# A change to a kernel

A Trainium2 kernel in raw Bass. Each change is traced through the code before it is run; then its result is given, and at the end why.

## The inputs

From the reference program:

~~~python
D_MODEL = 1024
BATCH = 1
SEQ = 512
DEPTH = 2
A_HEADS = 4
A_DK = 64
A_DV = 64
B_HEADS = 8
B_GROUPS = 2
B_HPG = B_HEADS // B_GROUPS
B_DH = 64
C_HEADS = 4
C_DH = 64
MIX_WIDTH = A_HEADS * A_DV + B_HEADS * B_DH + C_HEADS * C_DH
D_FF = 4 * D_MODEL
ROPE_THETA = 500000.0
ROT_DIM = B_DH // 4
EPS = 1e-6
NEG_BIG = -1e30
POS_BIG = 1e30
TINY = 1e-30
HGRN_CHUNK = 64
CMP_BLOCK = 32
CMP_STRIDE = 16
CMP_HIDDEN = 128
SEL_BLOCK = 64
SEL_TOPK = 16
WINDOW = 512
NSA_QBLOCK = 64
FOX_QBLOCK = 128
IN_SPLIT = (
    A_HEADS * A_DK, A_HEADS * A_DK, A_HEADS * A_DV, A_HEADS * A_DV,
    B_HEADS * B_DH,
    B_GROUPS * B_DH, B_GROUPS * B_DH,
    B_GROUPS * B_DH, B_GROUPS * B_DH,
    B_GROUPS * B_DH, B_GROUPS * B_DH,
    3 * B_HEADS,
    C_HEADS * C_DH, C_HEADS * C_DH, C_HEADS * C_DH, C_HEADS,
)
IN_WIDTH = sum(IN_SPLIT)
GRID_W = 64
Q_BLOCK = 128
A_HEAD_DIM = 64
A_ROT = A_HEAD_DIM // 4
A_Q = A_HEADS * 2 * A_HEAD_DIM
A_K = A_HEADS * 2 * A_HEAD_DIM
B_NOPE = 64
def setup_inputs(seed=0):
    out = dict(first_inputs(seed))
    for name, value in second_inputs(seed + 1).items():
        if name != "x":
            out[name + "_2"] = value
    return out
def setup_inputs(seed=0):
    import zlib
    import numpy as np
    out = dict(_drawn_inputs(seed))
    spreads = {}
    factors = {'hgrn_lb_logits': 2.873,
     'hgrn_onorm_g': 4.092,
     'nsa_qn_g': 8.0,
     'nsa_kn_g': 8.0,
     'nsa_cmp_pos': 5.445,
     'fox_qn_g': 5.579,
     'fox_kn_g': 6.067,
     'fox_fb': 27.41,
     'even_lam_q1_2': 7.242,
     'even_lam_k1_2': 8.0,
     'even_lam_q2_2': 8.0,
     'even_lam_k2_2': 6.391,
     'even_subln_g_2': 33.202,
     'even_q_norm_g_2': 8.0,
     'even_w_uq_2': 2.927,
     'even_kv_norm_g_2': 8.0,
     'odd_rel_bias_2': 43.86,
     'b_router_group_2': 6.918,
     'b_router_expert_2': 20.98}
    for name, (base, spread) in spreads.items():
        noise = np.random.default_rng([zlib.crc32(name.encode()), seed]).standard_normal(out[name].shape)
        drawn = base * np.exp(spread * noise) if base else spread * noise
        out[name] = jnp.asarray(drawn.astype(out[name].dtype))
    for name, factor in factors.items():
        out[name] = (out[name] * factor).astype(out[name].dtype)
    return out
~~~

## The kernel

This version passes the check below. Parts that the changes do not touch are left out, as marked.

~~~python
import math
from contextlib import ExitStack
import concourse.bass as bass
from concourse import mybir
F32 = mybir.dt.float32
F32R = mybir.dt.float32r
U32 = mybir.dt.uint32
ALU = mybir.AluOpType
ACT = mybir.ActivationFunctionType
AX = mybir.AxisListType
ADD, SUB, MUL, MAX, MIN = ALU.add, ALU.subtract, ALU.mult, ALU.max, ALU.min
NEG = -1e30
TINY = 1e-30
BOUND = 1e38
S, D = 512, 1024
# ... lines 16 to 29 left out
def constants():
# ... lines 31 to 43 left out
    for i in range(7):
        L = 1 << i
# ... lines 46 to 60 left out
    tok = 2 * (128 * np.arange(4)[None, :, None] + p[:, None, None]) + np.arange(2)[None, None, :]
# ... lines 62 to 76 left out
    def __init__(self, handle, step):
        self.h, self.step, self.n, self.at = handle, step, 0, {}
    def __call__(self, *key):
        self.n += self.step
        self.at[key] = self.n
        return self.h, self.step
class Sigs:
    def __init__(self, nc, ctx):
        self.nc, self.ctx, self.all = nc, ctx, {}
# ... lines 86 to 96 left out
    reciprocal = tensor_copy = memset = bn_stats = bn_aggr = max = max_index = tensor_single_scalar = _none
    tensor_tensor_reduce = dma_start = indirect_dma_start = copy_predicated = then_inc = _none
class Eng:
    def __init__(self, S, real):
        self.S, self.real, self.e, self.seen = S, real, Null(), {}
# ... lines 102 to 112 left out
    def wait_any(self, names, *key):
        if self.counting:
            return
        have = [n for n in names if key in self.S[n].at]
        assert have, (names, key)
        for n in have:
            self.wait_ge(n, *key)
    def then(self, name, inst, *key):
        key = key or ("step", self.S[name].n)
        inst.then_inc(*self.S[name](*key))
        self.wait_ge(name, *key)
    def wait_end(self, stage):
        if self.counting or stage is None:
            return
        for name, sig in self.S.all.items():
            if sig.step == 1 and sig.at["end", stage] > self.seen.get(name, 0):
                self.seen[name] = sig.at["end", stage]
                self.real.wait_ge(sig.h, self.seen[name])
def bc(ap, axis, n):
    a = ap.unsqueeze(axis)
    sh = list(a.shape)
    sh[axis] = n
    return a.broadcast_to(sh)
def lagged(n, *lags):
    for step in range(n + max(lags)):
        for ph, lag in enumerate(lags):
            if 0 <= step - lag < n:
                yield ph, step - lag
# ... lines 141 to 145 left out
class Kern:
    def __init__(self, nc, ctx, A, out, scr):
        self.nc, self.A, self.out, self.xd, self.yd, self.tab = nc, A, out, scr["xd"], scr["yd"], scr["tab"]
        self.total = 52900
        at = (nc.sbuf_base + 31) // 32 * 32
        ctx.enter_context(nc.sbuf_tensor("arena", [128, self.total], F32))
        self.mem = nc.alloc_sbuf_tensor_at("mem", [128, self.total], F32, offset=at)
        self.at, self.rounded = at, {}
        self.memu = ctx.enter_context(nc.sbuf_tensor("memu", [128, 160], U32))
        self.bank = [ctx.enter_context(nc.psum_tensor(f"ps{i}", [128, 512], F32)) for i in range(8)]
        self.osem = {n: ctx.enter_context(nc.semaphore("over_" + n)) for n in
                     ("idx", "w", "row", "gath", "turn", "xt", "up", "sig", "v", "down", "y", "out")}
        self.S = Sigs(nc, ctx)
        self.pe, self.dve, self.act = Eng(self.S, nc.tensor), Eng(self.S, nc.vector), Eng(self.S, nc.scalar)
        self.pool, self.sp = Eng(self.S, nc.gpsimd), Eng(self.S, nc.sync)
        self.top = self.pieces = 0
        self.layout()
    def m(self, off, n, parts=128, p0=0):
        assert off + n <= self.total, (off, n)
        return self.mem[p0:p0 + parts, off:off + n]
    def r(self, off, n):
        assert off + n <= self.total and n <= 4096, (off, n)
        if (off, n) not in self.rounded:
            self.rounded[off, n] = self.nc.alloc_sbuf_tensor_at(f"r{off}_{n}", [128, n], F32R,
                                                                offset=self.at + 4 * off)
        return self.rounded[off, n][:, :]
    def halves(self, off):
        return [self.r(off + 2048 * i, 2048).rearrange("p (k n) -> p k n", k=4) for i in range(2)]
    def block(self, off):
        hs = self.halves(off)
        return lambda kk: hs[kk // 4][:, kk % 4, :]
# ... lines 177 to 181 left out
    def layout(self):
        self.X = self.m(self.alloc(4096), 4096).rearrange("p (t n) -> p t n", t=4)
        self.HTo = self.alloc(4096)
        self.HT = self.m(self.HTo, 4096).rearrange("p (k n) -> p k n", k=8)
        self.slots = [self.alloc(4096) for _ in range(3)]
        self.spare = self.alloc(4096)
# ... lines 188 to 191 left out
        self.ident = const("ident")
# ... lines 193 to 205 left out
        A = self.A
# ... lines 207 to 227 left out
        self.L0 = self.top
# ... lines 229 to 233 left out
        self.chunks, self.where, self.before, self.freed = weight_chunks(self.A), {}, {}, {}
        held, order, at, even = {}, list(self.slots), 0, 0
# ... lines 236 to 265 left out
        sp = self.sp
# ... lines 267 to 286 left out
def dram_chunk(src, k, cols, parts=128):
    c0, n = cols
# ... lines 289 to 307 left out
        for half in range(2):
# ... lines 309 to 338 left out
    def __init__(self, K, name, prev):
        self.K, self.S, self.name, self.prev = K, K.S, name, prev.name if prev else None
        self.setup()
    def setup(self):
        pass
    def pe(self, pe):
        pass
    def act(self, act):
        pass
    def dve(self, dve):
        pass
    def pool(self, pool):
        pass
    def sp(self, sp):
        pass
# ... lines 354 to 356 left out
        K = self.K
# ... lines 358 to 365 left out
    def sp(self, sp):
        K, S = self.K, self.S
        for t in range(4):
            sp.e.dma_start(K.X[:, t, :], K.A["x"][0, 128 * t:128 * t + 128, :]).then_inc(*S["d_x"]("x"))
        for o, i in K.first_loads:
            sp.e.dma_start(o, i).then_inc(*S["d_c"]("c"))
        K.load_weights(-1)
    def pe(self, pe):
        pe.wait_ge("d_c", "c")
    def pool(self, pool):
        pool.wait_ge("d_c", "c")
    def act(self, act):
        K = self.K
# ... lines 379 to 384 left out
        K, S = self.K, self.S
# ... lines 386 to 407 left out
    def __init__(self, K, name, prev, lo, src=None, gain=None, scratch=0):
        self.lo, self.src, self.gain, self.scratch = lo, src, gain, scratch
        super().__init__(K, name, prev)
    def setup(self):
        K = self.K
# ... lines 413 to 417 left out
    def place(self, hs, u):
        return hs[u % 2][:, :, 128 * (u // 2):128 * (u // 2) + 128]
    def ps(self, u):
        return self.K.bank[4 + u % 4][:, :].rearrange("p (k n) -> p k n", k=4)
# ... lines 422 to 424 left out
        K, S = self.K, self.S
# ... lines 426 to 440 left out
        K, S = self.K, self.S
# ... lines 442 to 447 left out
                act.e.activation(self.place(self.hr, u), self.ps(u), ACT.Copy).then_inc(*S["nx_hi"](self.name, u))
# ... lines 449 to 471 left out
        K, S = self.K, self.S
# ... lines 473 to 480 left out
                                  self.ps(u)).then_inc(*S["nx_lo"](self.name, u))
# ... lines 482 to 506 left out
class Job:
    def __init__(self, mode, n, chunk, hi, lo, group, first=True, last=True, acts=None, dves=None):
        self.mode, self.n, self.chunk, self.hi, self.lo = mode, n, chunk, hi, lo
        self.group, self.first, self.last, self.acts, self.dves = group, first, last, acts, dves
# ... lines 511 to 513 left out
    def __init__(self, K, name, prev, jobs, entered=None):
        self.jobs, self.entered = jobs, entered or (prev.name if prev else None)
        super().__init__(K, name, prev)
    def setup(self):
        K = self.K
# ... lines 519 to 521 left out
        for i, (job, kk) in enumerate(self.plan):
# ... lines 523 to 525 left out
        K = self.K
        job, kk = self.plan[i]
# ... lines 528 to 533 left out
        S = self.S
        pe.wait_end(self.entered)
        for i, (job, kk) in enumerate(self.plan):
# ... lines 537 to 556 left out
        for i, (job, kk) in enumerate(self.plan):
# ... lines 558 to 565 left out
        job, kk = self.plan[i]
        w, wh, _ = self.piece(i)
# ... lines 568 to 575 left out
        for i, (job, kk) in enumerate(self.plan):
# ... lines 577 to 595 left out
    def sp(self, sp):
        K = self.K
        K.load_weights(K.names.index(self.jobs[-1].chunk))
def copies(dst, view=lambda ps: ps):
    def acts(act, st, job, j, ps):
        if j % 2 == 0:
            act.e.activation(dst(j), view(ps), ACT.Copy).then_inc(*st.S["dn_ev_a"](st.name, job.group, j))
    def dves(dve, st, job, j, ps):
        if j % 2:
            dve.e.tensor_copy(dst(j), view(ps)).then_inc(*st.S["dn_ev_v"](st.name, job.group, j))
    return {"acts": acts, "dves": dves}
def adds(K, n, alpha=None):
# ... lines 608 to 616 left out
    S, e = K.S, (act or dve).e
# ... lines 618 to 644 left out
        base = K.L0
# ... lines 646 to 649 left out
        self.V = self.PV[:, :, 540:1060].rearrange("p t (s d) -> p t s d", s=8)
# ... lines 651 to 664 left out
        self.SUM, self.mx = K.m(s + 48, 80), K.m(s + 128, 32).rearrange("p (t h) -> p t h", t=4)
# ... lines 666 to 672 left out
    def acts(act, st, job, j, ps):
        if j % 2 == 0:
            for c, n, dst, view in pieces:
                r = act.e.activation(dst(j), view(ps[:, c:c + n]), ACT.Copy)
            r.then_inc(*st.S["dn_ev_a"](st.name, job.group, j))
    def dves(dve, st, job, j, ps):
        if j % 2:
            for c, n, dst, view in pieces:
                r = dve.e.tensor_copy(dst(j), view(ps[:, c:c + n]))
            r.then_inc(*st.S["dn_ev_v"](st.name, job.group, j))
# ... lines 683 to 687 left out
class Mixer(Dense):
# ... lines 689 to 692 left out
        hi, lo = K.block(K.HTo), K.block(F.MIXo)
# ... lines 694 to 701 left out
        jobs = [Job("feat", 512, ("in", F.l, "gates"), hi, lo, 0, acts=self.gates_a)]
        self.group = {}
        for g, (c0, n) in enumerate(PROJ):
# ... lines 705 to 709 left out
        K, F = self.K, self.F
# ... lines 711 to 718 left out
        self.kc, self.sc, self.posb = K.m(s + 416, 128), K.m(s + 544, 256), [K.m(s + 800 + 8 * i, 1) for i in range(2)]
        self.hr = K.m(t, 256).rearrange("p (g i n) -> p g i n", g=2, i=4)
        self.kcd = K.m(t + 256, 256).rearrange("p (g n) -> p g n", g=2)
        K.frees(("cmp", F.l), "np_p", F.l, "hb", 1, 1)
    def sp(self, sp):
        K, S, l = self.K, self.S, self.F.l
        sp.wait_end(self.prev)
        sp.e.dma_start(self.w2, K.A["nsa_cmp_w2"][l].rearrange("w k n -> k w n")).then_inc(*S["d_cw2"](l))
        sp.e.dma_start(self.posr.rearrange("p (w n) -> p w n", w=2), K.A["nsa_cmp_pos"][l].rearrange("w p n -> p w n")).then_inc(*S["d_cpos"](l))
        K.load_weights(K.names.index(("cmp", l)))
# ... lines 729 to 739 left out
        S = self.S
        pe.wait_end(self.entered)
        for i, (job, kk) in enumerate(self.plan):
# ... lines 743 to 769 left out
        for i, (job, kk) in enumerate(self.plan):
# ... lines 771 to 799 left out
        for i, (job, kk) in enumerate(self.plan):
# ... lines 801 to 827 left out
        F, S = self.F, self.S
# ... lines 829 to 833 left out
        F, K, v = self.F, self.K, dve.e
        parts = [(F.KT[1][:, j, :], F.Ff[:, j, :], F.Kf[:, j, :], K.olb[:, F.l, j:j + 1], K.lb[:, F.l, j:j + 1])
                 for j in range(2)]
# ... lines 837 to 848 left out
        F, K, S, sid = self.F, self.K, self.S, self.name
# ... lines 850 to 874 left out
    def dve_masks(self, dve, lev):
        F, K, S, sid, v = self.F, self.K, self.S, self.name, dve.e
        for h in range(4):
# ... lines 878 to 882 left out
            else:
                L = 1 << (lev - 1)
# ... lines 885 to 891 left out
        F, K, S, sid = self.F, self.K, self.S, self.name
# ... lines 893 to 899 left out
        F, K, S, sid = self.F, self.K, self.S, self.name
        for lev, hh in ((8, h), (9, h), (9, 3)):
# ... lines 902 to 913 left out
    def dve_factors(self, dve, lev):
        F, S, sid, v = self.F, self.S, self.name, dve.e
        L = 1 << (lev - 1)
# ... lines 917 to 929 left out
    def pool(self, pool):
        F, S, sid, v = self.F, self.S, self.name, pool.e
# ... lines 932 to 935 left out
        for lev in range(1, 9):
            L = 1 << (lev - 1)
# ... lines 938 to 951 left out
        for _ in head_norm(self.K, act, None, "ho", (self.name,), *self.result()):
            yield
    def result(self):
        K, F = self.K, self.F
# ... lines 956 to 958 left out
        K, F, S, sid, v, g = self.K, self.F, self.S, self.name, dve.e, self.G
# ... lines 960 to 967 left out
        for _ in norm:
# ... lines 969 to 979 left out
        K, F = self.K, self.F
# ... lines 981 to 984 left out
        S, (x, sq, ss) = self.S, self.keys()
# ... lines 986 to 994 left out
        K, S, l, v, (x, sq, ss) = self.K, self.S, self.F.l, dve.e, self.keys()
# ... lines 996 to 1017 left out
        K, F = self.K, self.F
        t, c, n, gn, roped, _ = what
# ... lines 1020 to 1023 left out
        K, units, going = self.K, self.units(), []
# ... lines 1025 to 1043 left out
        K, F, S, l = self.K, self.F, self.S, self.F.l
# ... lines 1045 to 1086 left out
        K, F, S, l = self.K, self.F, self.S, self.F.l
# ... lines 1088 to 1108 left out
        K, F, S, l, v = self.K, self.F, self.S, self.F.l, dve.e
# ... lines 1110 to 1162 left out
        S, l, v = self.S, self.F.l, dve.e
# ... lines 1164 to 1176 left out
class Unit:
    def __init__(self, q, k, nk, mask, v, dv, group, col, first, last, ready=None):
        self.q, self.k, self.nk, self.mask, self.v, self.dv = q, k, nk, mask, v, dv
        self.group, self.col, self.first, self.last, self.ready = group, col, first, last, ready
class Attention(Stage):
    SB, TB, OB = (0, 1, 2), (3, 4), (5, 6, 7)
    def rings(self, off):
        K = self.K
        self.Sb, self.Eb, self.Tb, self.Mb = (
            [K.m(off + 512 * i, 512) for i in r] for r in (range(3), range(3, 7), range(7, 10), range(10, 12)))
# ... lines 1187 to 1192 left out
    def out(self, g):
        return self.K.bank[self.OB[g % len(self.OB)]]
    def pe_first(self, pe):
        pass
    def act_first(self, act):
        pass
    def dve_first(self, dve):
        pass
    def bias(self, dve, u):
        return self.units[u].mask
    def finish(self, dve, g):
        pass
    def pe_step(self, pe, u):
        pass
    def act_step(self, act, u):
        pass
# ... lines 1209 to 1285 left out
class Causal(Stage):
    UNITS, AHEAD = 20, 5
# ... lines 1288 to 1291 left out
    def __init__(self, K, name, prev, F, M):
        self.F, self.M = F, M
        super().__init__(K, name, prev)
# ... lines 1295 to 1377 left out
    def pe_turn(self, pe, key):
        bank, src = self.claim(pe, key), self.source(key)
        for t in range(4):
            r = pe.e.transpose(bank[:, 128 * t:128 * t + 128], src(t), self.K.ident)
        r.then_inc(*self.S["cz_turn"](self.name, *key))
# ... lines 1383 to 1749 left out
class Ffn(Dense):
    def __init__(self, K, name, prev, l, hlo):
# ... lines 1752 to 1757 left out
        jobs, g = [], 0
# ... lines 1759 to 1784 left out
    def relu_v(self, dve, st, job, j, ps):
        S, i, v = self.S, 16 * job.half + 4 * job.c + j, dve.e
        rb = self.R2[i % 4]
# ... lines 1788 to 1798 left out
class Norm(Stage):
    def __init__(self, K, name, prev, gains):
        self.gains = gains
        super().__init__(K, name, prev)
    def act(self, act):
# ... lines 1804 to 1808 left out
        for t in range(4):
            act.e.activation(K.X[:, t, :], K.X[:, t, :], ACT.Identity, bias=nb[:, t:t + 1],
                             scale=self.stats()[1][:, t, 1:2]).then_inc(*S["ln_a"](sid, t))
# ... lines 1812 to 1815 left out
    def dve(self, dve):
        K, S, sid, v = self.K, self.S, self.name, dve.e
        st, mv = self.stats()
# ... lines 1819 to 1840 left out
class Gains:
    def __init__(self, K, l, names, off):
        self.K, self.l, self.names = K, l, (names, l)
        self.gb, self.bb = K.m(off, 1024), K.m(off + 1024, 1024)
# ... lines 1845 to 1848 left out
class Out(Dense):
    def __init__(self, K, name, prev, chunk, lo, alpha=None, gains=None):
        self.loads = gains
        jobs = [Job("tok", 512, (*chunk, n), K.block(K.HTo), K.block(lo), n, **adds(K, n, alpha)) for n in range(2)]
        super().__init__(K, name, prev, jobs)
    def sp(self, sp):
        if self.loads:
            sp.wait_end(self.prev)
            self.loads.load(sp)
        super().sp(sp)
class Even:
    def __init__(self, K):
# ... lines 1861 to 1866 left out
        w0 = self.ro + Attention.SIZE
# ... lines 1868 to 1887 left out
class Diff(Attention):
    def __init__(self, K, name, prev, M):
        self.M = M
        super().__init__(K, name, prev)
    def setup(self):
# ... lines 1893 to 1901 left out
    def maps(self, u, m):
        t, h = divmod(u, 4)
        rows = slice(64 * m, 64 * m + 64)
        return self.M.QT[rows, h, 128 * t:128 * t + 128], self.M.KT[rows, h, :]
    def sp(self, sp):
        sp.wait_end(self.prev)
        for o, i in self.M.loads:
            sp.e.dma_start(o, i).then_inc(*self.S["d_even"]("even"))
    def pe_first(self, pe):
# ... lines 1911 to 1920 left out
    def act_first(self, act):
# ... lines 1922 to 1924 left out
        for k in range(8):
            t, q = divmod(k, 2)
            act.wait_ge("df_p", k)
            act.e.activation((M.QT, M.KT)[q][:, :, 128 * t:128 * t + 128],
                             K.bank[k % 4][:, :].rearrange("p (i n) -> p i n", i=4), ACT.Copy,
                             scale=(0.125, 1.0)[q]).then_inc(*S["df_a"](k))
# ... lines 1931 to 2000 left out
    def rows(self, t):
# ... lines 2002 to 2004 left out
    def dve(self, dve):
# ... lines 2006 to 2008 left out
        for ph, u in lagged(16, 0, 2, 6):
# ... lines 2010 to 2023 left out
            elif ph == 1:
                if u % 2:
# ... lines 2026 to 2028 left out
                    v.tensor_copy(self.Tb[u % 3], K.bank[self.TB[u % 2]][:, :]).then_inc(*S["at_ev_v"](sid, u))
            elif w.last:
                t = w.group
                dve.wait_ge("at_pv", sid, u)
# ... lines 2033 to 2035 left out
class MlaProj(Stage):
    def __init__(self, K, name, prev, M):
        self.M = M
        super().__init__(K, name, prev)
        K.frees(("mla",), "mp_p", "kv", 3, 1)
    def rows(self, t, i):
# ... lines 2042 to 2071 left out
    def act(self, act):
        K, M, S = self.K, self.M, self.S
        act.wait_end(self.prev)
        for t in range(4):
# ... lines 2076 to 2080 left out
            for i, (c0, n) in enumerate(((0, 512), (512, 256))):
                act.wait_ge("mp_p", "q", t, i)
                act.e.activation(M.UQ[:, t, c0:c0 + n], K.bank[1 + i][:, 0:n], ACT.Copy).then_inc(*S["mp_a"]("q", t, i))
            for i in range(2):
                act.wait_ge("mp_p", "kv", t, i)
                act.e.activation(M.UKV[:, t, 512 * i:512 * i + 512], K.bank[3 + i][:, :],
                                 ACT.Copy).then_inc(*S["mp_a"]("kv", t, i))
# ... lines 2088 to 2102 left out
    def sp(self, sp):
        self.K.load_weights(self.K.names.index(("mla",)))
class Mla(Attention):
    def __init__(self, K, name, prev, M, hg):
        self.M, self.hg = M, hg
        super().__init__(K, name, prev)
    def setup(self):
# ... lines 2110 to 2113 left out
        for t in range(4):
            for i in range(4):
                c0 = 128 * (4 * hg + i) + 64
                self.units.append(Unit(M.QT2[:, i, 128 * t:128 * t + 128], M.KT2[:, i, :], 512, None,
                                       lambda j, c0=c0: M.UKV[:, j, c0:c0 + 64], 64, t, 64 * i, i == 0, i == 3))
    def pe_first(self, pe):
        K, M, S, sid, hg = self.K, self.M, self.S, self.name, self.hg
        for t in range(4):
            pe.wait_ge("ml_v", sid, "kf", t)
            for q in range(2):
                if t >= 2:
                    pe.wait_ge("ml_a", sid, t - 2, q)
                for i in range(4):
                    src = M.UQ[:, t, 384 * hg + 96 * i:384 * hg + 96 * i + 96] if q == 0 else M.kf[:, 96 * i:96 * i + 96]
# ... lines 2128 to 2130 left out
    def act_first(self, act):
        K, M, S, sid = self.K, self.M, self.S, self.name
        for t in range(4):
            for q in range(2):
                act.wait_ge("ml_p", sid, t, q)
                act.e.activation((M.QT2, M.KT2)[q][:, :, 128 * t:128 * t + 128],
                                 K.bank[2 * (t % 2) + q][0:96, :].rearrange("p (i n) -> p i n", i=4), ACT.Copy,
                                 scale=(96.0 ** -0.5, 1.0)[q]).then_inc(*S["ml_a"](sid, t, q))
    def dve_first(self, dve):
        M, S, sid, hg, v = self.M, self.S, self.name, self.hg, dve.e
        kv = M.kf.rearrange("p (h d) -> p h d", h=4)
        for t in range(4):
            uk = M.UKV[:, t, 512 * hg:512 * hg + 512].rearrange("p (h d) -> p h d", h=4)
            if t:
                dve.wait_ge("ml_p", sid, t - 1, 1)
            v.tensor_copy(kv[:, :, 0:64], uk[:, :, 0:64]).then_inc(*S["ml_v"](sid, "kn", t))
            v.tensor_copy(kv[:, :, 64:96], bc(M.LC[:, t, 384:416], 1, 4)).then_inc(*S["ml_v"](sid, "kf", t))
    def finish(self, dve, t):
        v, c0 = dve.e, 512 + 256 * self.hg
        r = self.SUM[:, 4 * t:4 * t + 4]
        dve.then("at_f", v.reciprocal(r, r))
# ... lines 2152 to 2226 stand in the diff
        super().__init__(K, name, prev)
    def setup(self):
        K, o = self.K, self.K.L0
        self.wr = K.m(o, 288).rearrange("p (k n) -> p k n", k=8)
        self.rb, self.ei = K.m(o + 288, 36), K.m(o + 324, 32)
        self.lg = K.m(o + 400, 144).rearrange("p (t n) -> p t n", t=4)
        self.oh = K.m(o + 600, 256).rearrange("p (k t n) -> p k t n", k=2, t=4)
        self.gt = K.m(K.HTo + 3900, 8).rearrange("p (t k) -> p t k", t=4)
        self.idf = K.m(o + 924, 8)
# ... lines 2236 to 2238 left out
        def four(at, n):
            return K.m(q0 + at, 4 * n).rearrange("p (t n) -> p t n", t=4)
        self.gp, self.m8, self.ml, self.goh, self.ge, self.i8f = (
            four(*a) for a in ((0, 8), (32, 8), (64, 32), (192, 4), (208, 4), (224, 8)))
        self.a4, self.b4, self.c4 = (four(at, 1)[:, :, 0] for at in (256, 260, 264))
# ... lines 2244 to 2246 left out
    def sp(self, sp):
# ... lines 2248 to 2255 left out
        for t in range(4):
            sp.e.dma_start(K.xd[128 * t:128 * t + 128, :], K.X[:, t, :]).then_inc(*S["d_xd"](l))
# ... lines 2258 to 2284 left out
    def act(self, act):
        S, l = self.S, self.l
        act.wait_ge("rt_v", l, "ge")
        act.e.activation(self.ge, self.ge, ACT.Exp).then_inc(*S["rt_a"](l, "ge"))
        act.wait_ge("rt_v", l, "b4")
        act.e.activation(self.b4, self.b4, ACT.Exp).then_inc(*S["rt_a"](l, "b4"))
# ... lines 2291 to 2299 left out
    def dve(self, dve):
# ... lines 2301 to 2312 left out
        v.tensor_tensor(ge, lg[:, :, 0:4], bc(m8[:, :, 0], 2, 4), SUB).then_inc(*S["rt_v"](l, "ge"))
# ... lines 2314 to 2327 left out
        v.tensor_tensor(b4, m8[:, :, 1], m8[:, :, 0], SUB).then_inc(*S["rt_v"](l, "b4"))
# ... lines 2329 to 2353 left out
class Experts(Stage):
    RING = 4
    def __init__(self, K, name, prev, l, R):
        self.l, self.R = l, R
        super().__init__(K, name, prev)
    def setup(self):
# ... lines 2360 to 2377 left out
    def sp(self, sp):
        self.K.load_weights(self.K.names.index(("moe", self.l, NE - 1, 2)))
# ... lines 2380 to 2406 left out
    def turned(self, half):
        return self.K.bank[2 + half][:, :].rearrange("p (k n) -> p k n", k=4)
    def pe_turn(self, pe, e):
# ... lines 2410 to 2417 left out
    def pe_up(self, pe, e):
        K, S, l = self.K, self.S, self.l
        for i in range(8):
# ... lines 2421 to 2427 left out
            _, wh, wl = self.piece(e, i)
# ... lines 2429 to 2433 left out
    def pe_down(self, pe, e):
# ... lines 2435 to 2438 left out
        for i in range(8, 12):
            pe.wait_ge("ex_wl", l, e, i)
            _, wh, wl = self.piece(e, i)
            k = i - 8
            hh, hl = (a[:, 128 * k:128 * k + 128] for a in (self.HH, self.HL))
# ... lines 2444 to 2467 left out
    def act_high(self, act, n):
        _, e, i = self.turns[n]
# ... lines 2470 to 2472 left out
        w, wh, _ = self.piece(e, i)
# ... lines 2474 to 2513 left out
    def dve_low(self, dve, n):
        _, e, i = self.turns[n]
        dve.wait_ge("ex_wh", self.l, e, i)
        w, wh, wl = self.piece(e, i)
        dve.e.tensor_tensor(wl, w, wh.bitcast(F32), SUB).then_inc(*self.S["ex_wl"](self.l, e, i))
# ... lines 2519 to 2549 left out
class Overflow(Stage):
    def __init__(self, K, name, prev, l, R, E):
        self.l, self.R, self.E = l, R, E
        super().__init__(K, name, prev)
# ... lines 2554 to 2575 left out
    def block(self, e, r):
        K, l, A, s = self.K, self.l, self.K.A, self.K.osem
        nc, o1, bk = K.nc, K.o1, K.bank
        T, V, C, G, Y = nc.tensor, nc.vector, nc.scalar, nc.gpsimd, nc.sync
# ... lines 2580 to 2589 left out
        V.wait_ge(s["idx"], 16)
        V.tensor_single_scalar(ox, oi, 1, ALU.logical_shift_right).then_inc(s["row"], 1)
        V.memset(xg, 0.0).then_inc(s["row"], 1)
# ... lines 2593 to 2603 left out
        for half in range(2):
            V.wait_ge(s["turn"], half + 1)
# ... lines 2606 to 2615 left out
        C.activation(sg, bk[2][:, :], ACT.Exp, scale=-1.0).then_inc(s["sig"], 1)
        V.wait_ge(s["sig"], 1)
        V.tensor_scalar(sg, sg, 1.0, None, ADD).then_inc(s["v"], 1)
        V.wait_ge(s["v"], 1)
        V.reciprocal(sg, sg).then_inc(s["v"], 1)
        V.wait_ge(s["v"], 2)
        V.tensor_tensor(sg, sg, bk[2][:, :], MUL).then_inc(s["v"], 1)
        V.wait_ge(s["v"], 3)
        V.wait_ge(s["up"], 2)
        V.tensor_tensor(hd, sg, bk[3][:, :], MUL).then_inc(s["v"], 1)
# ... lines 2626 to 2631 left out
        for n in range(2):
            V.wait_ge(s["down"], n + 1)
            V.tensor_copy(yy[:, 512 * n:512 * n + 512], bk[4 + n][:, :]).then_inc(s["y"], 1)
# ... lines 2635 to 2644 left out
class Combine(Stage):
    def __init__(self, K, name, prev, l, R, gains):
        self.l, self.R, self.gains = l, R, gains
        super().__init__(K, name, prev)
    def setup(self):
        self.YB = self.K.m(self.K.L0, 8192).rearrange("p (t k n) -> p t k n", t=4, k=2)
    def sp(self, sp):
        K, l = self.K, self.l
        for t in range(4):
            sp.e.dma_start(self.YB[:, t], K.yd[256 * t:256 * t + 256, :].rearrange("(p k) n -> p k n", k=2)).then_inc(
                *self.S["d_yb"](l))
        self.gains.load(sp)
    def act(self, act):
        K, l = self.K, self.l
        for t in range(4):
            act.e.activation(K.X[:, t, :], K.X[:, t, :], ACT.Copy, scale=ALPHA).then_inc(*self.S["cb_a"](l, t))
# ... lines 2661 to 2668 left out
class Finish(Stage):
    def sp(self, sp):
        K = self.K
        sp.wait_end(self.prev)
        for t in range(4):
            sp.e.dma_start(K.out[0, 128 * t:128 * t + 128, :], K.X[:, t, :]).then_inc(*self.S["d_out"]("out"))
        sp.wait_ge("d_out", "out")
def stages(K):
    todo = []
    def add(cls, name, *args, **kw):
        todo.append(cls(K, name, todo[-1] if todo else None, *args, **kw))
        return todo[-1]
    base = K.L0
    add(Setup, "setup")
    for l in range(2):
        F = First(K, l)
        add(Turn, f"norm1_{l}", F.MIXo, gain=K.g[l]["g1"], scratch=F.W)
        M = add(Mixer, f"mixer_{l}", F)
        add(Causal, f"causal_{l}", F, M)
        add(Turn, f"mix_{l}", base, src=lambda t, F=F: F.MIX[:, t, :])
        add(Out, f"out_{l}", ("o", l), base)
        hlo = base + 16384
        add(Turn, f"norm2_{l}", hlo, gain=K.g[l]["g2"], scratch=base + 8192)
        add(Ffn, f"ffn_{l}", l, hlo)
    for l in range(2):
        if l == 0:
            M = Even(K)
            add(Turn, "even_x", M.lo, src=lambda t: K.X[:, t, :])
            hi, lo = K.block(K.HTo), K.block(M.lo)
            add(Dense, "even_proj", [
                Job("tok", 512 if c < 3 else 416, ("even", c), hi, lo, c,
                    **copies(lambda j, c=c: M.QKV[:, j, 512 * c:512 * c + 512] if c < 3 else M.LC[:, j, :]))
                for c in range(4)])
            add(Diff, "diff", M)
            add(MlaProj, "mla_proj", M)
            for hg in range(2):
# ... lines 2705 to 2720 stand in the diff
        R = add(Router, f"router_{l}", l, ln)
        E = add(Experts, f"experts_{l}", l, R)
        add(Overflow, f"overflow_{l}", l, R, E)
        gains = Gains(K, l, "ln2", base + 8192)
        add(Combine, f"combine_{l}", l, R, gains)
        add(Norm, f"ln2_{l}", gains)
    add(Finish, "finish")
    return todo
def build(nc, A, out, scr):
# ... lines 2730 to 2742 left out
def kernel(**inputs):
    import numpy as np
    import concourse.bacc as bacc
    from concourse.bass_utils import run_bass_kernel_spmd
    nc = bacc.Bacc("TRN2", target_bir_lowering=False, num_devices=1)
    data = {n: np.ascontiguousarray(inputs[n]) for n in _INS}
    data.update(constants())
    for n in ("norm1_g", "norm2_g"):
        data[n] = np.ascontiguousarray(data[n].reshape(2, 8, 128).transpose(0, 2, 1))
    data["nsa_cmp_pos"] = np.ascontiguousarray(
# ... lines 2753 to 2762 stand in the diff
        arrays[f"in_{n}"] = a
        A[n] = nc.dram_tensor(f"in_{n}", a.shape, mybir.dt.from_np(a.dtype), kind="ExternalInput").ap()
    out = nc.dram_tensor("out_0", (1, S, D), F32, kind="ExternalOutput").ap()
    scr = {"xd": nc.dram_tensor("xd", (S, D), F32, kind="Internal").ap(),
           "yd": nc.dram_tensor("yd", (2 * S, D), F32, kind="Internal").ap(),
           "tab": [nc.dram_tensor(f"tab{i}", (ROWS, NE), U32, kind="Internal").ap() for i in range(2)]}
    build(nc, A, out, scr)
    r = run_bass_kernel_spmd(nc, [arrays], core_ids=[0])
    return r.results[0]["out_0"]
~~~

## The check

Each version is built for the chip and then run in the instruction-level simulator with its race detector on. The run must end, and the outputs must be finite and agree with the reference within bounds. A version can fail by a data race, a semaphore race, a deadlock, NaN or inf, wrong values, a read of memory that it has not written, or a refusal by the build. The simulator fills memory that was never written with NaN and refuses most reads of bytes that still belong to an earlier tile. The race detector takes semaphore waits and drains, with what follows from them, as order. Queue order serves between TensorE's matmuls and transposes, except in the row-tile case below; on another engine it does not order a compute instruction's write after an earlier compute instruction's read, whatever the distance. It also counts as data races, when nothing orders them, two engines on one PSUM bank and 32-partition quadrant, reads included; two matmuls from different row tiles of one tiling mode into one bank and quadrant; and two Pool instructions in which different Q7 cores both read or both write the same 16 partitions, the cores being counted from each operand's start partition. A wait on an engine's compute instruction covers its earlier compute instructions. Most reads of SBUF or PSUM bytes last written under another tensor's name are refused, padding included.

## Change 1, to the kernel above

~~~diff
--- before.py
+++ after.py
@@ -2152,75 +2152,234 @@
         dve.then("at_fin", v.tensor_tensor(self.M.MIX[:, t, c0:c0 + 256].rearrange("p (h d) -> p h d", h=4),
                                            self.out(t)[:, 0:256].rearrange("p (h d) -> p h d", h=4), bc(r, 2, 64), MUL),
                  self.name, t)
-class Odd(Attention):
+class ColumnTurn(Turn):
+    def __init__(self, K, name, prev, lo, src, into):
+        self.into = into
+        super().__init__(K, name, prev, lo, src=src)
+    def parts(self, u):
+        t = u // 2
+        if self.into:
+            yield (lambda hs: hs[u % 2].rearrange("p k (c r) -> p k r c", r=8)[:, :, 2 * t:2 * t + 2, :],
+                   self.ps(u).rearrange("p k (r c) -> p k r c", r=2))
+            return
+        turned = self.ps(u).rearrange("p k (c r) -> p k r c", r=8)
+        for c0, first, n in ((16 * t + 8, 0, 16),) if t < 3 else ((56, 0, 8), (0, 8, 8)):
+            yield (lambda hs, c0=c0, n=n: hs[u % 2].rearrange("p k (r c) -> p k r c", r=8)[:, :, :, c0:c0 + n],
+                   turned[:, :, :, first:first + n])
+    def act(self, act):
+        act.wait_end(self.prev)
+        for u in range(8):
+            act.wait_ge("nx_turn", self.name, u)
+            for place, ps in self.parts(u):
+                r = act.e.activation(place(self.hr), ps, ACT.Copy)
+            r.then_inc(*self.S["nx_hi"](self.name, u))
+    def dve(self, dve):
+        dve.wait_end(self.prev)
+        for u in range(8):
+            dve.wait_ge("nx_hi", self.name, u)
+            for place, ps in self.parts(u):
+                r = dve.e.tensor_tensor(place(self.lr), ps, place(self.hr).bitcast(F32), SUB)
+            r.then_inc(*self.S["nx_lo"](self.name, u))
+class Odd(Stage):
+    UNITS = 32
+    @staticmethod
+    def memory(K):
+        o = K.L0
+        return (K.m(o, 8192).rearrange("p (t n) -> p t n", t=4),
+                K.m(o + 8192, 4160).rearrange("p (t h d) -> p t h d", t=4, h=16))
+    @staticmethod
+    def jobs(K, lo):
+        S, (QK, V) = K.S, Odd.memory(K)
+        def shifted(c):
+            def acts(act, st, job, j, ps):
+                act.e.activation(QK[0:64, j, 512 * c:512 * c + 512], ps[64:128, :], ACT.Copy,
+                                 scale=0.125).then_inc(*S["dn_ev_a"](st.name, job.group, j))
+            def dves(dve, st, job, j, ps):
+                dve.e.tensor_scalar(QK[64:128, (j + 3) % 4, 512 * c:512 * c + 512], ps[0:64, :], 0.125, None,
+                                    MUL).then_inc(*S["dn_ev_v"](st.name, job.group, j))
+            return {"acts": acts, "dves": dves}
+        hi, lo = K.block(K.HTo), K.block(lo)
+        for c in range(6):
+            if c < 2:
+                how = shifted(c)
+            elif c < 4:
+                how = copies(lambda j, c=c: QK[:, j, 512 * c:512 * c + 512])
+            else:
+                how = copies(lambda j, c=c: V[:, j, 8 * c - 32:8 * c - 24, 0:64],
+                             lambda ps: ps.rearrange("p (h d) -> p h d", d=64))
+            yield Job("tok", 512, ("odd", c), hi, lo, c, **how)
     def setup(self):
         K = self.K
-        o = K.L0
-        self.QKV = K.m(o, 12288).rearrange("p (t n) -> p t n", t=4)
-        self.rings(o + 12288)
-        w0 = o + 12288 + self.SIZE
-        self.TBs = [K.m(w0 + 896 * i, 896) for i in range(2)]
-        self.QK = [K.m(K.HTo + 1024 * i, 1024) for i in range(3)]
-        self.SUM = K.m(K.HTo + 3072, 128)
-        self.units = []
+        o, self.QK, self.V = K.L0 + 12352, *self.memory(K)
+        self.tiles = []
+        for at in (o, o + 3072, K.HTo):
+            self.tiles.append([[K.r(at + 1536 * i + 512 * w, 512) for w in range(3)] for i in range(2)])
+        self.B = [K.m(o + 6144 + 1024 * i, 1024) for i in range(4)]
+        self.Sb = [K.m(o + 10240 + 512 * i, 512) for i in range(3)]
+        self.Eb = [K.m(at, 512) for at in (o + 11776, K.HTo + 3072, K.HTo + 3584)]
+        self.Tb = [K.m(K.spare + 512 * i, 512) for i in range(3)]
+        self.NM = K.m(K.spare + 1536, 64)
+        self.R = K.m(K.spare + 1600, 64)
+        self.due = {}
+        for k in range(2, 16):
+            self.due.setdefault(max(0, 2 * k - 5), []).append(k)
+    def q(self, h):
+        return self.tiles[h // 2 % 3][h % 2][0]
+    def turned(self, k):
+        return self.K.bank[6 if k == 1 else 7]
+    def on_act(self, n):
+        return n % 4 != 3
+    def sp(self, sp):
+        sp.wait_end("ln2_0")
         for h in range(16):
-            hp, hh = divmod(h, 2)
-            rows, qb = slice(64 * hh, 64 * hh + 64), self.QK[hp % 3]
-            for t in range(4):
-                s0 = 64 * (6 - 2 * t)
-                self.units.append(Unit(qb[rows, 128 * t:128 * t + 128], qb[rows, 512:1024], 512,
-                                       self.TBs[h % 2][:, s0:s0 + 512],
-                                       lambda j, h=h: self.QKV[:, j, 2048 + 64 * h:2112 + 64 * h], 64, h, 64 * t,
-                                       t == 0, t == 3))
-    OB = (5, 6)
-    def sp(self, sp):
-        rel = self.K.A["rel"]
-        sp.wait_end(self.prev)
-        for h in range(16):
-            if h >= 2:
-                sp.wait_ge("at_max", self.name, 4 * (h - 2) + 3)
-            tb, s = self.TBs[h % 2], self.S[f"d_rel{h % 2}"]
-            sp.e.dma_start(tb[0:64, :], rel[h, :, 1:15, :].rearrange("c j n -> c (j n)")).then_inc(*s(h))
-            sp.e.dma_start(tb[64:128, :], rel[h, :, 0:14, :].rearrange("c j n -> c (j n)")).then_inc(*s(h))
-    def turn_heads(self, pe, k):
-        K, S, sid, (hp, q) = self.K, self.S, self.name, divmod(k, 2)
-        if k >= 1:
-            pe.wait_ge("od_a", sid, k - 1)
-        for t in range(4):
-            c = 1024 * q + 128 * hp
-            r = pe.e.transpose(K.bank[7][:, 128 * t:128 * t + 128], self.QKV[:, t, c:c + 128], K.ident)
-        r.then_inc(*S["od_p"](sid, k))
-    def evacuate_heads(self, act, k):
-        K, S, sid, (hp, q) = self.K, self.S, self.name, divmod(k, 2)
+            if h >= 4:
+                sp.wait_ge("at_max", self.name, 2 * (h - 4) + 1)
+            sp.e.dma_start(self.B[h % 4], self.K.A["rel"][h]).then_inc(*self.S[f"d_rel{h % 4}"](h))
+    def pe_turn(self, pe, k):
+        K, S, sid, (hp, keys) = self.K, self.S, self.name, (k // 2, k % 2 == 0)
+        if k >= 2:
+            pe.wait_ge("cz_lo", sid, 0 if k == 2 else k - 1)
+        for t in range(4):
+            c = 1024 * keys + 128 * hp
+            r = pe.e.transpose(self.turned(k)[:, 128 * t:128 * t + 128], self.QK[:, t, c:c + 128], K.ident)
+        r.then_inc(*S["cz_turn"](sid, k))
+    def pe_scores(self, pe, n):
+        K, S, sid, (h, half) = self.K, self.S, self.name, divmod(n, 2)
+        q, k1, k2 = self.tiles[h // 2 % 3][h % 2]
+        pe.wait_ge("cz_lo", sid, h // 2 * 2 + 1)
+        pe.wait_ge("cz_dup", sid, h // 2, h % 2)
+        if n >= 3:
+            pe.wait_ge("at_max", sid, n - 3)
+        for u in (2 * half, 2 * half + 1):
+            o = K.bank[n % 3][:, 256 * (u % 2):256 * (u % 2) + 256]
+            qs = q[:, 128 * u:128 * u + 128]
+            for c, k0, w in ((0, 128 * u, 256),) if u < 3 else ((0, 384, 128), (128, 0, 128)):
+                for i, k in enumerate((k1, k2)):
+                    r = pe.e.matmul(o[:, c:c + w], qs, k[:, k0:k0 + w], start=i == 0, stop=i == 1)
+        r.then_inc(*S["at_qk"](sid, n))
+    def pe_weights(self, pe, n):
+        K, S, sid = self.K, self.S, self.name
+        pe.wait_ge("at_exp", sid, n)
+        if n >= 2:
+            pe.wait_any(("at_ev_a", "at_ev_v"), sid, n - 2)
+        for i in range(4):
+            c = slice(128 * i, 128 * i + 128)
+            r = pe.e.transpose(K.bank[3 + n % 2][:, c], self.Eb[n % 3][:, c], K.ident)
+        r.then_inc(*S["at_turn"](sid, n))
+    def pe_values(self, pe, n):
+        K, S, sid, (h, half) = self.K, self.S, self.name, divmod(n, 2)
+        pe.wait_any(("at_ev_a", "at_ev_v"), sid, n)
+        if n == 0:
+            pe.wait_ge("od_one", sid)
+        if half == 0 and h >= 2:
+            pe.wait_ge("at_fin", sid, h - 2)
+        for u in (2 * half, 2 * half + 1):
+            for i in range(2):
+                w = self.Tb[n % 3][:, 256 * (u % 2) + 128 * i:256 * (u % 2) + 128 * i + 128]
+                r = pe.e.matmul(self.out(h)[:, 65 * u:65 * u + 65], w, self.V[:, (u + i) % 4, h, :], start=i == 0,
+                                stop=i == 1)
+        r.then_inc(*S["at_pv"](sid, n))
+    def out(self, h):
+        return self.K.bank[5 + h % 2]
+    def pe(self, pe):
+        pe.wait_end(self.prev)
+        self.pe_turn(pe, 0)
+        self.pe_turn(pe, 1)
+        for n in range(self.UNITS + 4):
+            for k in self.due.get(n, ()):
+                self.pe_turn(pe, k)
+            if n < self.UNITS:
+                self.pe_scores(pe, n)
+            if 0 <= n - 2 < self.UNITS:
+                self.pe_weights(pe, n - 2)
+            if n >= 4:
+                self.pe_values(pe, n - 4)
+    def act_high(self, act, k):
+        S, sid, (hp, keys) = self.S, self.name, (k // 2, k % 2 == 0)
         if hp >= 3:
-            act.wait_ge("at_qk", sid, 8 * (hp - 3) + 7)
-        act.wait_ge("od_p", sid, k)
-        act.e.activation(self.QK[hp % 3][:, 512 * q:512 * q + 512], K.bank[7][:, :], ACT.Copy,
-                         scale=(0.125, 1.0)[q]).then_inc(*S["od_a"](sid, k))
-    def pe_first(self, pe):
-        self.turn_heads(pe, 0)
-        self.turn_heads(pe, 1)
-    def act_first(self, act):
-        self.evacuate_heads(act, 0)
-        self.evacuate_heads(act, 1)
-    def pe_step(self, pe, u):
-        if u % 8 == 0:
-            pe.wait_ge("od_a", self.name, u // 4 + 1)
-        if u % 4 == 0 and u < 56:
-            self.turn_heads(pe, u // 4 + 2)
-    def act_step(self, act, u):
-        if u % 4 == 2 and u < 56:
-            self.evacuate_heads(act, u // 4 + 2)
-    def bias(self, dve, u):
-        dve.wait_ge(f"d_rel{u // 4 % 2}", u // 4)
-        return self.units[u].mask
-    def finish(self, dve, h):
-        v = dve.e
-        r = self.SUM[:, 4 * h:4 * h + 4]
-        dve.then("at_f", v.reciprocal(r, r))
-        dve.then("at_fin", v.tensor_tensor(self.QKV[:, :, 64 * h:64 * h + 64],
-                                           self.out(h)[:, 0:256].rearrange("p (t d) -> p t d", t=4), bc(r, 2, 64), MUL),
-                 self.name, h)
+            act.wait_ge("at_qk", sid, 4 * (hp - 3) + 3)
+        act.wait_ge("cz_turn", sid, k)
+        for i in range(2):
+            rows = slice(64 * i, 64 * i + 64)
+            r = act.e.activation(self.tiles[hp % 3][i][1 if keys else 0][rows, :], self.turned(k)[rows, :], ACT.Copy)
+        r.then_inc(*S["cz_hi"](sid, k))
+    def act(self, act):
+        S, sid = self.S, self.name
+        act.wait_end(self.prev)
+        self.act_high(act, 0)
+        self.act_high(act, 1)
+        for ph, n in lagged(self.UNITS, 0, 2):
+            if ph == 0:
+                for k in self.due.get(n, ()):
+                    self.act_high(act, k)
+                act.wait_ge("at_max", sid, n)
+                if n >= 3:
+                    act.wait_ge("at_turn", sid, n - 3)
+                for i in range(2):
+                    c = slice(256 * i, 256 * i + 256)
+                    r = act.e.activation(self.Eb[n % 3][:, c], self.Sb[n % 3][:, c], ACT.Exp,
+                                         bias=self.NM[:, 2 * n + i:2 * n + i + 1], scale=-1.0)
+                r.then_inc(*S["at_exp"](sid, n))
+            elif self.on_act(n):
+                act.wait_ge("at_turn", sid, n)
+                if n >= 3:
+                    act.wait_ge("at_pv", sid, n - 3)
+                act.e.activation(self.Tb[n % 3], self.K.bank[3 + n % 2][:, :], ACT.Copy).then_inc(*S["at_ev_a"](sid, n))
+    def dve_low(self, dve, k):
+        S, sid, (hp, keys) = self.S, self.name, (k // 2, k % 2 == 0)
+        dve.wait_ge("cz_hi", sid, k)
+        for i in range(2):
+            q, k1, k2 = self.tiles[hp % 3][i]
+            rows, other = slice(64 * i, 64 * i + 64), slice(64 - 64 * i, 128 - 64 * i)
+            hi, low = (k1, k2[rows, :]) if keys else (q, q[other, :])
+            r = dve.e.tensor_tensor(low, self.turned(k)[rows, :], hi[rows, :].bitcast(F32), SUB)
+        r.then_inc(*S["cz_lo"](sid, k))
+    def dve(self, dve):
+        K, S, sid, v = self.K, self.S, self.name, dve.e
+        dve.wait_end(self.prev)
+        self.dve_low(dve, 0)
+        self.dve_low(dve, 1)
+        for ph, n in lagged(self.UNITS, 0, 2, 5):
+            h, half = divmod(n, 2)
+            if ph == 0:
+                dve.wait_ge(f"d_rel{h % 4}", h)
+                dve.wait_ge("at_qk", sid, n)
+                if n >= 3:
+                    dve.wait_ge("at_exp", sid, n - 3)
+                for i in range(2):
+                    c, b = slice(256 * i, 256 * i + 256), 512 * half + 256 * i
+                    r = v.tensor_tensor_reduce(self.Sb[n % 3][:, c], K.bank[n % 3][:, c],
+                                               self.B[h % 4][:, b:b + 256], -1.0, 3e38, ADD, MIN,
+                                               self.NM[:, 2 * n + i:2 * n + i + 1])
+                r.then_inc(*S["at_max"](sid, n))
+                for k in self.due.get(n, ()):
+                    self.dve_low(dve, k)
+            elif ph == 1:
+                if not self.on_act(n):
+                    dve.wait_ge("at_turn", sid, n)
+                    if n >= 3:
+                        dve.wait_ge("at_pv", sid, n - 3)
+                    v.tensor_copy(self.Tb[n % 3], K.bank[3 + n % 2][:, :]).then_inc(*S["at_ev_v"](sid, n))
+            elif half:
+                dve.wait_ge("at_pv", sid, n)
+                o = self.out(h)[:, 0:260].rearrange("p (t d) -> p t d", t=4)
+                r = self.R[:, 4 * h:4 * h + 4]
+                dve.then("at_f", v.reciprocal(r, o[:, :, 64]))
+                v.tensor_tensor(self.QK[:, :, 64 * h:64 * h + 64], o[:, :, 0:64], bc(r, 2, 64),
+                                MUL).then_inc(*S["at_fin"](sid, h))
+    def pool(self, pool):
+        S, sid = self.S, self.name
+        pool.wait_end(self.prev)
+        pool.then("od_one", pool.e.memset(self.V[:, :, :, 64], 1.0), sid)
+        for hp in range(8):
+            pool.wait_ge("cz_lo", sid, 2 * hp)
+            if hp >= 3:
+                pool.wait_ge("at_qk", sid, 4 * (hp - 3) + 3)
+            for i in range(2):
+                rows, other = slice(64 * i, 64 * i + 64), slice(64 - 64 * i, 128 - 64 * i)
+                _, k1, k2 = self.tiles[hp % 3][i]
+                pool.then("cz_dup", pool.e.tensor_copy(k1[other, :], k2[rows, :].bitcast(F32)))
+                pool.then("cz_dup", pool.e.tensor_copy(k2[other, :], k1[rows, :].bitcast(F32)), sid, hp, i)
 class Router(Stage):
     def __init__(self, K, name, prev, l, ln):
         self.l, self.ln = l, ln.name
@@ -2705,16 +2864,16 @@
                 add(Mla, f"mla_{hg}", M, hg)
             mixed, lo, chunk = lambda t: M.MIX[:, t, :], base, ("even_o",)
         else:
-            lo = base + 12288
-            add(Turn, "odd_x", lo, src=lambda t: K.X[:, t, :])
-            qkv = K.m(base, 12288).rearrange("p (t n) -> p t n", t=4)
-            add(Dense, "odd_proj", [
-                Job("tok", 512, ("odd", c), K.block(K.HTo), K.block(lo), c,
-                    **copies(lambda j, c=c: qkv[:, j, 512 * c:512 * c + 512])) for c in range(6)])
+            lo = base + 12352
+            add(ColumnTurn, "odd_x", lo, lambda t: K.X[:, t, :], True)
+            add(Dense, "odd_proj", list(Odd.jobs(K, lo)))
             add(Odd, "odd")
-            mixed, chunk = lambda t: qkv[:, t, 0:1024], ("odd_o",)
+            mixed, chunk = lambda t: Odd.memory(K)[0][:, t, 0:1024], ("odd_o",)
         gains = Gains(K, l, "ln1", base + 22300)
-        add(Turn, f"mix2_{l}", lo, src=mixed)
+        if l == 0:
+            add(Turn, "mix2_0", lo, src=mixed)
+        else:
+            add(ColumnTurn, "mix2_1", lo, mixed, False)
         add(Out, f"out2_{l}", chunk, lo, alpha=ALPHA, gains=gains)
         ln = add(Norm, f"ln1_{l}", gains)
         add(Turn, f"route_x_{l}", None, src=lambda t: K.X[:, t, :])
@@ -2753,10 +2912,18 @@
         data["nsa_cmp_pos"].reshape(2, 2, 16, 128).transpose(0, 1, 3, 2))
     data["hgrn_lb_logits"] = np.ascontiguousarray(data["hgrn_lb_logits"].reshape(2, 2, 128).transpose(2, 1, 0).reshape(128, 4))
     rb = np.asarray(inputs["odd_rel_bias_2"])[0]
-    rel = np.full((16, 64, 15, 64), NEG, np.float32)
-    for c in range(64):
-        c0 = min(max(c - 8, 0), 48)
-        rel[:, c, :, c0:c0 + 16] = rb[:, :, c0 - c + 15:c0 - c + 31]
+    rel = np.full((16, 128, 4, 2, 128), NEG, np.float32)
+    for p in range(128):
+        r = p % 8
+        for u in range(4):
+            c = (16 * u + 8 + p // 8) % 64
+            c0 = min(max(c - 8, 0), 48)
+            for i in range(2):
+                for kc in range(16 * ((u + i) % 4), 16 * ((u + i) % 4) + 16):
+                    if c0 <= kc < c0 + 16:
+                        at = 8 * (kc % 16)
+                        rel[:, p, u, i, at:at + 8] = rb[:, 7 - r:15 - r, kc - c + 15]
+    rel = rel.reshape(16, 128, 1024)
     data["rel"] = rel
     arrays, A = {}, {}
     for n, a in data.items():
~~~

### Trace

1. The hunks, in order.
- `ColumnTurn`: reorders tokens while copying `ps(u)` (banks 4 to 7) into `hr` and `lr`; signals `nx_hi`, `nx_lo`.
- `Odd.memory`, `jobs`: `QK` at L0 (8192 words), `V` at L0+8192 (4160); for c<2 both ACT and DVE evacuate `ps`.
- `Odd.setup`: float32r `tiles`, `B`, `Sb`, `Eb`, `Tb`, `NM`, `R`, `due`.
- `Odd.sp`, `pe`, `act`, `dve`, `pool`: banks 0 to 2 scores, 3 and 4 weights, 5 and 6 output, 6 and 7 turns; semaphores `cz_*`, `at_*`, `od_one`, `d_rel0..3`.
- `stages`: `lo` moves to base+12352; the new classes are used.
- `kernel`: `rel` becomes [16, 128, 1024].

2. Space and overlap. With o = L0+12352, `tiles` take o..o+6144 and HTo..HTo+3072. `B` takes o+6144..o+10240, `Sb` runs to o+11776 and `Eb[0]` to o+12288, that is L0+24640. `K.total` is unchanged; the value of L0 rests on lines left out, so the assert in `m` cannot be evaluated. `sp` starts after the end of `"ln2_0"`, during the projection. Its target `B` is L0+18496..22592, and the `lo` block is L0+12352..16448, so these are disjoint. `gains` at L0+22300 overlaps `B[3]`, but its load follows `sp.wait_end(self.prev)` in `Out.sp`, well after the last read of `B`.

3. `shifted`. Do ACT and DVE collide on one bank? ACT reads `ps[64:128]` (quadrants 2, 3) and DVE reads `ps[0:64]` (quadrants 0, 1). The Trainium skill's "PSUM — Partial Sum Buffer" states that different quadrants of one bank may be accessed together. The writes go to `QK[0:64, j]` and `QK[64:128, (j+3)%4]`, which are disjoint and cover every row over j=0..3. The lines of `Dense` that release the bank are left out.

4. The `due` table: max(0, 2k−5) gives k=2 at n=0, k=3 at 1, k=4 at 3, and k=15 at 25. `pe_scores(n)` needs `cz_lo` of 2hp+1. For hp=1 (n=4) that is k=3, issued at DVE step 1. For hp=7 (n=28) it is k=15, at step 25. `pe_turn(4)` at PE step 3 waits `cz_lo` 3, which needs `at_qk` 1 and `cz_hi` 3, both issued earlier. ACT step 1 issues `act_high(3)` after Exp 0, which needs only `at_max` 0. No cycle forms.

5. Banks 6 and 7. k=0 uses bank 7 and k=1 bank 6. k=2 waits `cz_lo` 0, and k≥3 waits `cz_lo` k−1, whose DVE wait on `cz_hi` covers ACT's read. Head 1's output first writes bank 6 at `pe_values(2)`, after `pe_scores(0)` waited `cz_lo` 1. Later heads are held by `pe.wait_ge("at_fin", sid, h - 2)`.

6. Ring reuse. Scores bank n%3: PE waits `at_max` n−3. `Sb`: DVE waits `at_exp` n−3. `Eb`: ACT waits `at_turn` n−3. Banks 3 and 4: `wait_any` on n−2. `Tb`: both evacuators wait `at_pv` n−3. `B[h%4]`: SP waits `at_max` 2(h−4)+1, and each `d_rel` semaphore has one DMA in flight. `tiles[hp%3]`: ACT waits `at_qk` 4(hp−3)+3. For k=6 that is `at_qk` 3, needed at ACT step 7 and issued at PE step 3. `dve_low` inherits this wait through `cz_hi`, and Pool waits on it itself. `at_qk` also covers Pool's earlier reads through `cz_dup`.

7. The result overwrites `QK[:, :, 64h:64h+64]`. Its reader is the turn k=2hp+1, which precedes `pe_values` on the PE, and DVE waits `at_pv` n. `reciprocal` is ordered before the multiply by `dve.then("at_f", ...)`.

8. Names in the tiles. Each tile has one cached `r{off}_512` name. Rows of q: ACT writes `rows`, DVE writes `other`. Rows of k1: ACT writes `rows`, Pool `other`. Rows of k2: DVE writes `rows`, Pool `other`. All 128 partitions are written before the matmul, through `cz_lo` 2hp+1 and `cz_dup` (hp, i). For i=0, q·k1 + q·k2 = qh·kh + ql·kl + qh·kl + ql·kh, the full product. For i=1 the halves swap and the sum is the same.

9. Pool instructions. Each copy is followed by a wait on its own increment (`pool.then`), so no two Pool instructions are unordered. The `od_one` memset fills column 64 of `V` before `pe_values(0)`.

10. Operand legality in `dve_low`: `turned(k)[rows]` is PSUM and `hi[rows]` is SBUF, both starting at 64i; the output starts at `other` for q and at 64i for k2. The Trainium skill's "VectorE: DVE Perf Modes" restricts start partitions among SBUF inputs, and there is only one. `tensor_tensor_reduce` has one PSUM input and one SBUF input. Whether a Pool copy may move partitions 0..63 to 64..127, or write float32r, the Trainium skill does not say.

11. Accumulation bits. In `pe_scores`, each column group runs `start` then `stop` before the next group opens. For u=3 the groups are columns 256..384 and 384..512. A later `start` clears bits, not data, and no group stays open. `pe_values` does the same on columns 65u..65u+65, at most 260.

12. Layout. Inbound, source position (t, r', c) goes to (c, r=2t+r'), so the new token is 8c+r. Query tile u takes rows 0..63 from tile u partitions 64..127 (columns 16u+8..16u+15). It takes rows 64..127 from tile u+1 (columns 16u+16..16u+23, mod 64). This matches `c = (16u+8+p//8) % 64`. For u=0, c=8..23 needs kc 0..30, inside tiles 0 and 1. For u=3, c=56..63 needs 48..63 (tile 3) and c=0..7 needs 0..15 (tile 0), matching `(0,384,128),(128,0,128)` and `V[(u+i)%4]`. Outbound, t<3 lands at 16t+8; t=3 splits into (56, 0, 8) and (0, 8, 8), covering all 64 columns.

13. The bias index. The old code had query row r=2t+half, s0 = 64(6−2t). Partitions 0..63 read j = 1+6−2t+kr = kr−r+7, and partitions 64..127 read j = 6−2t+kr = kr−r+7. The new `rb[:, 7-r:15-r, kc-c+15]` gives the same row and column index.

14. Softmax. `Sb` = −(s+b), `NM` = min = −max, and Exp(−Sb + NM) = exp(s+b−max) ≤ 1. Masked entries give 0. Every row has 128 valid keys in its 256 columns, so the sum in column 64 is at least 1 and the reciprocal is finite. `Sb` and `NM` are read after `at_max` n, raised by the second instruction and covering the first.

15. Same-engine neighbours. In `ColumnTurn` the two parts of t=3 write disjoint columns. DVE reads `ps(u)` only after `nx_hi` u. ACT working on u+1 uses another bank. The PE side of `Turn` is left out. In `Odd`, ACT reads bank 7 before DVE through `cz_hi`, and banks 3 and 4 have one evacuator per n.

16. Weighing. No printed line shows a fault in order, coverage or index. The riskiest new accesses are the rewrites of `tiles[hp % 3]` by three engines, closed by `act.wait_ge("at_qk", sid, 4 * (hp - 3) + 3)` and the same wait on Pool. Next is the reuse of bank 6, closed by `cz_lo` 1. What stays open is the build's view of the partition-shifted Pool copy and the waits in the left-out `Dense` and `Turn` lines. The version is expected to pass.

Verdict before the run: it passes the check (chance of passing: 66 in 100).

### Result

The version passed the check. It also gave the right result on a Trainium2 chip.

## Why change 1 passed

A near version read memory that it had not written, or went out of bounds:

~~~text
RuntimeError: Attempt to read data for sbuf tensor mem_49 (id: 7) accessed memory that's potentially conflicting with
  - r4096_2048_53 (line 169, 
~~~

From that version to this one:

~~~diff
--- before.py
+++ after.py
@@ -2179,10 +2179,6 @@
             dve.wait_ge("nx_hi", self.name, u)
             for place, ps in self.parts(u):
-                r = dve.e.tensor_tensor(place(self.lr), ps, place(self.hf), SUB)
+                r = dve.e.tensor_tensor(place(self.lr), ps, place(self.hr).bitcast(F32), SUB)
             r.then_inc(*self.S["nx_lo"](self.name, u))
-    def setup(self):
-        super().setup()
-        K = self.K
-        self.hf = [K.m(K.HTo + 2048 * i, 2048).rearrange("p (k n) -> p k n", k=4) for i in range(2)]
 class Odd(Stage):
     UNITS = 32
@@ -2375,5 +2371,5 @@
         S, sid = self.S, self.name
         pool.wait_end(self.prev)
-        pool.e.memset(self.V[:, :, :, 64], 1.0).then_inc(*S["od_one"](sid))
+        pool.then("od_one", pool.e.memset(self.V[:, :, :, 64], 1.0), sid)
         for hp in range(8):
             pool.wait_ge("cz_lo", sid, 2 * hp)
~~~

The change held at the place where a float32r tile written by ACT is read back by DVE. In `ColumnTurn.act` the high part is written through `place(self.hr)`, and `ColumnTurn.dve` reads it as `place(self.hr).bitcast(F32)`: the same tensor, only viewed as F32.

The near version read `place(self.hf)`, built from `K.m(K.HTo + 2048 * i, 2048)`, a slice of `mem`. `self.X` takes the first 4096 words and `self.HTo` comes next, so HTo is likely 4096, and `r()` names the first half of that block `r4096_2048`. The message names this pair: a read of `mem_49` against `r4096_2048_53`. The instruction is not named; it is likely the `tensor_tensor` for u=0, which reads half 0. The definition of `hr` is left out.

The rule comes from the check and the message: most reads of bytes last written under another tensor's name are refused. The bytes and the wait `dve.wait_ge("nx_hi", self.name, u)` are the same in both versions, so this is likely a checker matter only; the near version on a chip is not run. The second hunk, `pool.then("od_one", ...)`, orders the memset before the first Pool copy. The memset reads nothing, so that hunk is not the fault the message reports.

`Odd` keeps the same rule. `dve_low` and the Pool copies read `hi`, `k1` and `k2` through `.bitcast(F32)`. `Eb[1]` and `Eb[2]` use `mem` at HTo+3072..HTo+4096, clear of the third set of `tiles` (HTo..HTo+3072), and the Exp writes them under that name before the transposes read them.

The trace in hindsight. Steps 5, 6 and 8 decided it; step 8 checked tensor names for the `Odd` tiles. The trace never applied that check to `ColumnTurn`'s read of `hr`, where the near version failed; step 15 covered only columns, order and banks there.

Step 4 holds but is brief at "Exp 0, which needs only `at_max` 0". ACT step 0 first runs `act_high(2)` (`due[0]` holds k=2), which waits `cz_turn` 2. `pe_turn(2)` precedes `pe_scores(0)` on the PE, so `at_max` 0 already implies that signal, and no cycle forms.

Steps 2, 3 and 15 rested on left-out lines. The result settles them: the space assert, the release of banks in `Dense`, the PE side of `Turn`. It settles step 10 too: the partition-shifted Pool copy into float32r builds and gave right values on the chip.

To carry over. When a change adds a read of SBUF bytes that can be reached under two tensor names (a float32r tensor over a shared arena), find the last writer's tensor and confirm the read uses that tensor, through a bitcast if the dtype differs.
